# A change to a kernel

A Trainium2 kernel in Tile. Each change is traced through the code before it is run; then its result is given, and at the end why.

## The inputs

From the reference program:

~~~python
D_MODEL = 1024
BATCH = 1
SEQ = 256
DEPTH = 1
HEAD_DIM = 64
FOX_HEADS = 6
DIL_CONFIGS = ((128, 1), (512, 4), (2048, 16))
DIL_HEADS_PER_GROUP = 2
DIL_GROUPS = len(DIL_CONFIGS)
DIL_HEADS = DIL_HEADS_PER_GROUP * DIL_GROUPS
MEM_HEADS = 4
MEM_LEN = 256
FOX_W = FOX_HEADS * HEAD_DIM
DIL_W = DIL_HEADS * HEAD_DIM
MEM_W = MEM_HEADS * HEAD_DIM
N_BRANCHES = 3
QBLK = 128
DBLK = 128
T5_BUCKETS = 32
T5_MAX_EXACT = T5_BUCKETS // 2
T5_MAX_DISTANCE = 2048
N_EXPERTS = 32
TOP_K = 4
D_FF_EXPERT = D_MODEL
SWIGLU_LIMIT = 7.0
SWIGLU_ALPHA = 1.702
EBLK = 128
LN_EPS = 1e-5
DEEPNORM_ALPHA = (2 * DEPTH) ** 0.25
DEEPNORM_BETA = (8 * DEPTH) ** -0.25
OFF_FOX_QKV = 0
OFF_FOX_F = OFF_FOX_QKV + 3 * FOX_W
OFF_DIL_QKV = OFF_FOX_F + FOX_HEADS
OFF_MEM_Q = OFF_DIL_QKV + 3 * DIL_W
OFF_GATES = OFF_MEM_Q + MEM_W
D_IN = OFF_GATES + N_BRANCHES * D_MODEL
kernel_name = 'hybrid_fox_dilated_mem_moe_block'
~~~

The reference program's inputs, by name, type and shape:

~~~text
x: float32 [1, 256, 1024]
mem: float32 [1, 256, 1024]
w_in: float32 [1, 1024, 5638]
b_fgate: float32 [1, 6]
t5_bias: float32 [32, 6]
w_mem_kv: float32 [1, 1024, 512]
w_br_fox: float32 [1, 384, 1024]
w_br_dil: float32 [1, 384, 1024]
w_br_mem: float32 [1, 256, 1024]
w_out: float32 [1, 1024, 1024]
ln1_g: float32 [1, 1024]
ln1_b: float32 [1, 1024]
w_router: float32 [1, 1024, 32]
b_router: float32 [1, 32]
w_exp_in: float32 [1, 32, 1024, 2048]
b_exp_in: float32 [1, 32, 2048]
w_exp_out: float32 [1, 32, 1024, 1024]
b_exp_out: float32 [1, 32, 1024]
ln2_g: float32 [1, 1024]
ln2_b: float32 [1, 1024]
~~~

## The kernel

This version passes the check below. Parts that the changes do not touch are left out, as marked.

~~~python
import math
from contextlib import ExitStack
import numpy as np
import concourse.bass as bass
import concourse.tile as tile
from concourse import mybir
from concourse.bass import ds
from concourse._compat import with_exitstack
F32 = mybir.dt.float32
F32R = mybir.dt.float32r
BF16 = mybir.dt.bfloat16
I32 = mybir.dt.int32
AF = mybir.ActivationFunctionType
ALU = mybir.AluOpType
AX = mybir.AxisListType
PSUM = bass.MemoryType.PSUM
DRAM = bass.MemoryType.DRAM
P = 128
T = 256
D = 1024
KD = D // P
HD = 64
NE = 32
TOPK = 4
C = 64
FF = 1024
NEG = -1e30
ALPHA = 2.0 ** 0.25
EPS = 1e-5
LIMIT = 7.0
SWA = 1.702
SHIFT = 1000.0
DILS = (1, 4, 16)
GB = 2
LASTK = 2
CI, CIO, CSEL, CSUM, CUS, CI2 = 0, 128, 256, 288, 320, 448
CNU, CM, COH, CEND = 448, 704, 960, 1344
# ... lines 38 to 59 left out
def group_rows():
    g = np.zeros((3, 6), np.float32)
    for h in range(6):
        g[h // 2, h] = 1.0
    return g
@with_exitstack
def block_kernel(ctx: ExitStack, tc: tile.TileContext, x, xT, memT, w_in, b_fgate, t5, w_mem_kv, w_br, w_out,
                 ln, ln1c, w_router, b_router, w1, b1, w2, b2, cst, grp, out):
    nc = tc.nc
    kp = lambda ap: ap.rearrange("(k p) f -> p k f", p=P)
    more_, extra_ = [], []
    const = ctx.enter_context(tc.tile_pool(name="const", bufs=1))
    slots = ctx.enter_context(tc.tile_pool(name="slots", bufs=1))
    dram = ctx.enter_context(tc.tile_pool(name="dram", bufs=1, space=DRAM))
    def slot(i, k, f):
        pool = {"m": more_, "e": extra_}.get(i[0], slots)
        pool = pool[0] if isinstance(pool, list) else pool
        t = pool.tile([P, {"m0": 4096}.get(i, 1024 if i[0] == "w" else 2048)], F32, tag=i, name="slot_" + i)
        return t[:, 0:k * f].rearrange("p (k f) -> p k f", k=k)
    c2 = const.tile([P, CI2], F32, name="c2")
    ident, IOTA, SEL = c2[:, CI:CIO], c2[:, CIO:CSEL], c2[:, CSEL:CSUM]
    lnc = const.tile([P, 2, KD], F32, name="lnc")
    place = lambda i, dt, name: const.tile([P, D], dt, tag=f"zn{i}", name=name)
    gate = const.tile([P, 2, NE], F32, name="gate")
    posx = const.tile([P, 2, NE], F32, name="posx")
    gov = const.tile([P, 2, NE], F32, name="gov")
    over = const.tile([P, 1], I32, name="over")
    sel_bf = const.tile([P, NE], BF16, name="sel_bf")
    b1s = const.tile([P, 2 * FF], BF16, name="b1s")
    b2s = const.tile([P, D], BF16, name="b2s")
    lnr = const.tile([C, 512], F32R, name="lnr")
    s = const.tile([P, 2, GB, C], F32R, name="s")
    def places(b):
        for tt in range(2):
            i = nc.vector.tensor_tensor(
                s[:, tt], IOTA[:, None, 0:C].to_broadcast([P, GB, C]),
                posx[:, tt, b * GB:(b + 1) * GB, None].to_broadcast([P, GB, C]), op=ALU.is_equal)
        return i.ins
    pacc_s = ctx.enter_context(ExitStack())
    with ExitStack() as s1:
        s5 = s1.enter_context(ExitStack())
        pp = s5.enter_context(tc.tile_pool(name="pp", bufs=3, space=PSUM))
        s2 = s1.enter_context(ExitStack())
        pa = s2.enter_context(tc.tile_pool(name="pa", bufs=1, space=PSUM))
        at = s2.enter_context(tc.tile_pool(name="at", bufs=2))
        cs = at.tile([P, CEND - CI2], F32, name="cs", bufs=1)
        CONST = lambda a, b: cs[:, a - CI2:b - CI2]
        NU, MASK = CONST(CNU, CM), CONST(CM, COH)
        tab = at.tile([35, 6], F32, name="tab", bufs=1)
        bf_b = at.tile([P, 6], F32, name="bf_b", bufs=1)
        n_raw, n_w = [0], [0]
        FIRST = (("s", 3, 384), ("p", 4, 512)) * 3 + (("pT", 2, 512), ("p", 4, 512), ("pT", 2, 512))
        def split(src, hi, lo):
            k, f = src.shape[1:]
            if n_raw[0] < len(FIRST):
                tag, n, m = FIRST[n_raw[0]]
                w = at.tile([P, 2, m], F32, tag=tag, name="raw", bufs=n).rearrange("p a b -> p (a b)")[:, 0:k * f]
                w = w.rearrange("p (k f) -> p k f", k=k)
            else:
                w = slot(f"w{n_raw[0] % 4}", k, f)
            n_raw[0] += 1
            nc.sync.dma_start(w, src)
            nc.scalar.copy(hi, w)
            nc.vector.tensor_sub(lo, w, hi.bitcast(F32))
        def halves(i):
            v = [slot(i + j, KD, T).rearrange("p (s k) f -> p s k f", s=2) for j in "01"]
            return lambda u, k: v[k // 4][:, u, k % 4].bitcast(F32R), v
        def load_x(v, src, k0, k1):
            k = slice(k0 % 4, k0 % 4 + k1 - k0)
            split(src[:, k0:k1], *(v[k0 // 4][:, u, k].bitcast(F32R) for u in range(2)))
        def weights(src, ring, step=2, before=None):
            pieces = []
            k, f = src.shape[1:]
# ... lines 133 to 148 left out
        EARLY, LATE = (4, 5, 6, 7, 0, 1, 2, 3), (4, 5, 6, 7)
        def product(ps, a, b, ca, cb, ks, first=True, last=True):
            for j, k in enumerate(ks):
                for i, (u, v) in enumerate(((0, 0), (0, 1), (1, 0))):
                    nc.tensor.matmul(ps, a(u, k)[:, ca], b(v, k)[:, cb], start=first and i + j == 0,
                                     stop=last and i == 2 and j == len(ks) - 1)
        def cols(i, n=P):
            return slice(i * n, (i + 1) * n)
        def tokens(xt, w, c0, n, tt, name, ps=None):
            ps = ps or pp.tile([P, 512], F32, tag="pp", name=name)
            product(ps[:, :n], xt, w, cols(tt), slice(c0, c0 + n), range(KD))
            return ps
        def qk(xt, w, c0, n, scale, name, rev=False):
            t = at.tile([P, 3, T], F32, tag="qk", name=name, bufs=4)
            for b in range(n):
                ps = pp.tile([P, 512], F32, tag="pp", name=name)
                product(ps[:, :T], w, xt, slice(c0 + b * P, c0 + (b + 1) * P), slice(0, T), range(KD))
                if rev:
                    nc.vector.tensor_scalar_mul(t[:, b, ::-1], ps[:, :T], 0.125)
                elif scale:
                    nc.scalar.mul(t[:, b, :], ps[:, :T], 0.125)
                else:
                    nc.vector.tensor_copy(t[:, b, :], ps[:, :T])
            return t
# ... lines 173 to 178 left out
        v_m = at.tile([P, 2, 384], F32, tag="v", name="v_m", bufs=3)
        for tt in range(2):
            ps = tokens(mT, wkv, 256, 256, tt, "ps_v", pa.tile([P, 512], F32, tag="po", name="po_v") if tt else None)
# ... lines 182 to 190 left out
        CAUSAL, TURNED, ALL = ((0, 0), (1, 0), (1, 1)), ((0, 0), (0, 1), (1, 0)), ((0, 0), (0, 1), (1, 0), (1, 1))
        def rows(blocks):
            n = [sum(q == i for q, _ in blocks) * P for i in range(2)]
            return (0, n[0]), (n[0], n[0] + n[1])
        def scores(qt_, kt_, pr, blocks, name):
            sc = pa.tile([P, 2, 512], F32, tag="sc", name=name)
            for j in range(2):
                r = slice(j * HD, (j + 1) * HD)
                for q, (a, b) in enumerate(rows(blocks)):
                    nc.tensor.matmul(sc[:, j, a:b], qt_[r, pr, q * P:(q + 1) * P], kt_[r, pr, 0:b - a], start=True, stop=True)
            return sc
        def exps(sc, blocks, bias, name, s=None):
            st = at.tile([P, 3, 4], F32, tag="st", name="st_" + name, bufs=5)
            p = at.tile([P, 2, 512], F32, tag="p", name="p_" + name, bufs=4)
# ... lines 205 to 209 left out
            else:
                if s is None:
                    s = at.tile([P, 2, 384], F32, tag="s", name="s_" + name, bufs=3)
# ... lines 213 to 224 left out
        def weighted(p, blocks, sc4, v, vc, pr, name):
# ... lines 226 to 229 left out
            pT = at.tile([P, 2, 512], F32, tag="pT", name="pT_" + name, bufs=2)
            for j in range(2):
                for q, (a, b) in enumerate(rows(blocks)):
                    nc.vector.tensor_scalar_mul(p[:, j, a:b], p[:, j, a:b], sc4[:, 2 * j + q:2 * j + q + 1])
                pt = pa.tile([P, 512], F32, tag="pt", name="pt_" + name, bufs=2)
# ... lines 235 to 240 left out
            po = pa.tile([P, 512], F32, tag="po", name="po_" + name)
# ... lines 242 to 246 left out
            if blocks is TURNED:
                o = at.tile([P, T], F32, tag="o", name="o_" + name)
# ... lines 249 to 254 left out
        for pr in range(2):
            p, st = exps(scores(q_m, k_m, pr, ALL, "sc_m"), ALL, None, "m")
            rd = at.tile([P, 4], F32, tag="rd", name="rd", bufs=1)
# ... lines 258 to 261 left out
        v_f = at.tile([P, 2, 384], F32, tag="v", name="v_f", bufs=3)
        z = at.tile([P, 4, 2, 6], F32, tag="z", name="z", bufs=1)
        for tt in range(2):
# ... lines 265 to 271 left out
        logf = at.tile([P, 2, 4, NE], F32, tag="logf", name="logf", bufs=1)
        nc.gpsimd.memset(logf, 0.0)
        for tt in range(2):
# ... lines 275 to 279 left out
        pt = pa.tile([P, 512], F32, tag="po", name="po_t")
        nc.tensor.matmul(pt[0:6, :384], tab, CONST(COH, CEND)[0:35], start=True, stop=True)
        tw = at.tile([P, 2, 384], F32, tag="s", name="tw", bufs=3)[0:6, 0]
        nc.vector.tensor_copy(tw, pt[0:6, :384])
        td = dram.tile([6, 384], F32, name="td")
        nc.gpsimd.dma_start(td, tw)
        toep = at.tile([P, 6, T], F32, name="toep", bufs=1)
        toep_load = nc.gpsimd.dma_start(toep, bass.AP(tensor=td.tensor, offset=td.offset, ap=[[1, P], [384, 6], [1, T]]))
        po = pa.tile([P, 512], F32, tag="po", name="po_c")
# ... lines 289 to 291 left out
        ckf = at.tile([P, T], F32, tag="o", name="ckf")
        nc.vector.tensor_copy(ckf, po[:, 0:T])
        ckp = at.tile([P, T], BF16, name="ckp", bufs=1)
        pt = pa.tile([P, 512], F32, tag="pt", name="pt_c", bufs=2)
        for q in range(2):
            nc.tensor.transpose(pt[:, 32 * q:32 * (q + 1)], ckf[0:32, q * P:(q + 1) * P], ident[0:32, 0:32])
        cq = at.tile([P, 64], F32, tag="cq", name="cq", bufs=1)
        nc.vector.tensor_copy(cq, pt[:, 0:64])
        parts(nc.vector, ckf, ckp)
        for pr in range(3):
            dec = at.tile([P, 2, 384], F32, tag="s", name="dec", bufs=3)
            ck = pa.tile([P, 2, T], F32, tag="pt", name="pt_d", bufs=2)
# ... lines 304 to 312 left out
            rd = at.tile([P, 4], F32, tag="rd", name="rd", bufs=1)
            nc.vector.reciprocal(rd, st[:, 2])
            weighted(p, CAUSAL, rd, v_f, pr * P, pr, "f")
        def early_gate(b):
            wg = weights(w_in[f"g{2 * b}"], LATE)
            for m in range(4):
                ps = pp.tile([P, 512], F32, tag="pp", name="ps_g")
                product(ps[:, :T], wg, xTs, cols(m), slice(0, T), range(KD))
                nc.scalar.activation(gate01[:, 4 * b + m], ps[:, :T], AF.Sigmoid)
# ... lines 322 to 324 left out
        v_d = at.tile([P, 2, 384], F32, tag="v", name="v_d", bufs=3)
        dil = []
        lse = at.tile([P, 6, 12], F32, tag="lse", name="lse", bufs=1)
# ... lines 328 to 341 left out
        mg = at.tile([P, 3, 4], F32, tag="mg", name="mg", bufs=1)
# ... lines 343 to 358 left out
        TILES = {"reuse_waits": "tile"}
        s5.close()
        more_.append(ctx.enter_context(tc.tile_pool(name="more", bufs=1, **TILES)))
        p3 = s1.enter_context(tc.tile_pool(name="p3", bufs=2, side="right", **TILES))
        s3 = s1.enter_context(ExitStack())
        s4 = s1.enter_context(ExitStack())
        pg = s4.enter_context(tc.tile_pool(name="pg", bufs=1, **TILES))
        pz = s3.enter_context(tc.tile_pool(name="pz", bufs=8, space=PSUM, **TILES))
        def bank(name):
            return pz.tile([P, 512], F32, tag="z", name=name)
        zT = [place(2 + tt, F32, "zT").rearrange("p (k f) -> p k f", k=KD) for tt in range(2)]
        wsum = p3.tile([P, 2, 4, NE], F32, name="wsum", bufs=1)
        xs = p3.tile([P, 2, D], F32, name="xs", bufs=1)
        nc.gpsimd.dma_start(xs, x.rearrange("(t p) d -> p t d", p=P))
        br_b = p3.tile([P, NE], F32, name="br_b", bufs=1)
        nc.gpsimd.dma_start(br_b, b_router.partition_broadcast(P))
        wrb = p3.tile([P, 2, KD, NE], F32, name="wrb", bufs=1)
        nc.gpsimd.dma_start(wrb[:, 0], kp(w_router))
        us_bf = p3.tile([P, 2, P], BF16, name="us_bf", bufs=1)
# ... lines 378 to 381 left out
        ones = p3.tile([P, P], F32, name="ones", bufs=1)
# ... lines 383 to 386 left out
        rows_ = p3.tile([P, 2, NE], F32, name="rows_", bufs=1)
# ... lines 388 to 404 left out
        for c in range(2):
            gates = [gate01[:, 4 * b:4 * b + 4] for b in range(2)] if c == 0 else []
            for b in range(len(gates), 3):
# ... lines 408 to 412 left out
                g = pg.tile([P, 4, T], F32, tag=f"gt{b}", name=f"gt{b}", bufs=1) if b else slot("h3", 4, T)
# ... lines 414 to 416 left out
            mg_t.append(pg.tile([P, 2, 4, T], F32, tag=f"mg{c}", name=f"mg{c}", bufs=1))
# ... lines 418 to 432 left out
        py = s3.enter_context(tc.tile_pool(name="py", bufs=1, space=PSUM, side="right", **TILES))
        y = [[py.tile([P, 512], F32, tag=f"y{tt}{c}", name=f"y{tt}{c}") for c in range(2)] for tt in range(2)]
        pz = s3.enter_context(tc.tile_pool(name="pr", bufs=2, space=PSUM, **TILES))
        def bank2(name):
            return pz.tile([P, 512], F32, tag="q", name=name)
        ps = bank2("ps_w")
# ... lines 439 to 442 left out
        for k in range(KD - LASTK):
            for tt in range(2):
                for c in range(2):
                    product(y[tt][c], mgT, wo, cols(tt), cols(c, 512), (k,), k == 0, False)
        zero = p3.tile([P, NE], F32, name="zero", bufs=1)
        nc.gpsimd.memset(zero, 0.0)
        st = p3.tile([P, 2, 2, 6], F32, name="st", bufs=1)
        def turn_back(tt, k0, n):
            ps = bank("ps_z")
            for i in range(n):
                nc.tensor.transpose(ps[:, cols(i)], xs[:, tt, cols(k0 + i)], ident)
            nc.scalar.copy(zT[tt][:, k0:k0 + n], ps[:, 0:n * P].rearrange("p (a b) -> p a b", a=n))
        DVE, ACT, POOL = mybir.EngineType.DVE, mybir.EngineType.Activation, mybir.EngineType.Pool
        mask = p3.tile([P, 2, NE], BF16, name="mask", bufs=1)
        mv = [p3.tile([P, 4], F32, tag="mv", name="mv") for tt in range(2)]
        lu = [p3.tile([P, NE], F32, tag="lu", name="lu") for tt in range(2)]
        lg = [p3.tile([P, NE], F32, tag="lg", name="lg") for tt in range(2)]
        m8 = [p3.tile([P, 8], F32, tag="m8", name="m8") for tt in range(2)]
        gt = [p3.tile([P, 3, NE], F32, tag="gt", name="gt") for tt in range(2)]
        sm = [p3.tile([P, 1], F32, tag="sm", name="sm") for tt in range(2)]
        rp = [p3.tile([P, P], F32, tag="rp", name="rp") for tt in range(2)]
        most = p3.tile([P, 1], F32, name="most", bufs=1)
        pr, pl = [None, None], [None, None]
        def last_product(tt, c0, n):
            c = c0 // 512
            product(y[tt][c][:, c0 % 512:c0 % 512 + n], mgT, wo, cols(tt), slice(c0, c0 + n), range(KD - LASTK, KD), False, True)
        def residual_in(tt, c0, n):
            zt = xs[:, tt, c0:c0 + n]
            nc.vector.scalar_tensor_tensor(zt, zt, ALPHA, y[tt][c0 // 512][:, c0 % 512:c0 % 512 + n], op0=ALU.mult, op1=ALU.add)
        def half_stats(tt, c):
            nc.vector.bn_stats(st[:, tt, c], xs[:, tt, cols(c, 512)])
        def variance(tt):
            nc.vector.bn_aggr(mv[tt][:, 0:2], st[:, tt].rearrange("p a b -> p (a b)"))
            nc.vector.tensor_scalar_add(mv[tt][:, 2:3], mv[tt][:, 1:2], EPS)
            nc.scalar.sqrt(mv[tt][:, 2:3], mv[tt][:, 2:3])
        def scale(tt):
            m = mv[tt]
            nc.vector.reciprocal(m[:, 3:4], m[:, 2:3])
            nc.vector.tensor_scalar(m[:, 2:3], m[:, 0:1], m[:, 3:4], -1.0, op0=ALU.mult, op1=ALU.mult)
            nc.vector.scalar_tensor_tensor(lu[tt], rows_[:, 0], m[:, 2:3], rows_[:, 1], op0=ALU.mult, op1=ALU.add)
        def route(tt, ks):
            if ks[0] == 0:
                pr[tt] = bank2("ps_r")
            for k in ks:
                nc.tensor.matmul(pr[tt][32 * (k % 4):32 * (k % 4) + 32, 0:P], wrb[:, 0, k, :], zT[tt][:, k], start=k < 4, stop=k >= 4)
        def logits(tt):
            nc.scalar.copy(rp[tt], pr[tt][:, 0:P])
            pl[tt] = bank2("ps_l")
            nc.tensor.matmul(pl[tt][:, 0:NE], rp[tt], c2[:, CSUM:CUS], start=True, stop=True)
        def choice(tt):
            nc.vector.scalar_tensor_tensor(lg[tt], pl[tt][:, 0:NE], mv[tt][:, 3:4], lu[tt], op0=ALU.mult, op1=ALU.add)
            nc.vector.max(m8[tt], lg[tt])
            g, fourth = gt[tt], m8[tt][:, 3:4]
            nc.vector.tensor_scalar(g[:, 0], lg[tt], fourth, None, op0=ALU.is_gt, op1=ALU.add, accum_out=sm[tt])
            nc.vector.tensor_scalar(g[:, 1], lg[tt], fourth, None, op0=ALU.is_equal)
            nc.vector.tensor_tensor_scan(g[:, 2], g[:, 1], zero, sm[tt], op0=ALU.add, op1=ALU.add)
            nc.vector.scalar_tensor_tensor(g[:, 2], g[:, 2], float(TOPK), g[:, 1], op0=ALU.is_le, op1=ALU.mult)
            nc.vector.tensor_add(mask[:, tt, :], g[:, 0], g[:, 2])
        zn_hi, zn_lo = ([place(2 * i + tt, F32R, n) for tt in range(2)] for i, n in enumerate(("zn_hi", "zn_lo")))
        def normal(tt, cc, eng):
            zn, m = xs[:, tt, cc], mv[tt]
            a = nc.scalar.activation(zn_hi[tt][:, cc], zn, AF.Identity, scale=m[:, 3:4], bias=m[:, 2:3])
            nc.vector.tensor_scalar(zn, zn, m[:, 0:1], m[:, 3:4], op0=ALU.subtract, op1=ALU.mult)
            return a.ins, eng.tensor_sub(zn_lo[tt][:, cc], zn, zn_hi[tt][:, cc].bitcast(F32)).ins
        with tc.manual_schedule(engines={DVE, ACT, POOL}):
# ... lines 508 to 541 left out
            nc.tensor.matmul(ps[:, 2 * NE:3 * NE], us_bf[:, 1, :], mask[:, 0, :], start=True, stop=False)
            nc.tensor.matmul(ps[:, 2 * NE:3 * NE], us_bf[:, 1, :], mask[:, 1, :], start=False, stop=True)
            first = normal(1, cols(0, 256), nc.gpsimd)
            pos = ps[:, 0:2 * NE].rearrange("p (a b) -> p a b", a=2)
            nc.vector.scalar_tensor_tensor(posx, mask, -SHIFT, pos, op0=ALU.mult, op1=ALU.add)
            first += (places(0),)
        with ExitStack() as after:
            for i in first:
                after.enter_context(tc.issue_after(i))
            nc.vector.tensor_reduce(most, ps[:, 2 * NE:3 * NE], axis=AX.X, op=ALU.max)
            nc.vector.tensor_copy(over, most)
# ... lines 553 to 556 left out
            for tt in range(2):
                ex = p3.tile([P, NE], F32, tag="ex", name="ex")
                sx = p3.tile([P, 4], F32, tag="smx", name="smx")
                nc.vector.tensor_scalar_mul(sx[:, 0:1], m8[tt][:, 0:1], -1.0)
                nc.scalar.activation(ex, lg[tt], AF.Exp, bias=sx[:, 0:1])
                nc.vector.scalar_tensor_tensor(ex, ex, 1.0, mask[:, tt, :], op0=ALU.mult, op1=ALU.mult, accum_out=sx[:, 1:2])
                nc.vector.reciprocal(sx[:, 2:3], sx[:, 1:2])
                nc.vector.tensor_scalar_mul(gate[:, tt, :], ex, sx[:, 2:3])
            nc.vector.scalar_tensor_tensor(gov, posx, C - SHIFT, gate, op0=ALU.is_ge, op1=ALU.mult)
        s4.close()
        extra_.append(ctx.enter_context(tc.tile_pool(name="extra", bufs=1, **TILES)))
        s3.close()
        pacc = pacc_s.enter_context(tc.tile_pool(name="pacc", bufs=1, space=PSUM, side="right", **TILES))
        acc = [[pacc.tile([P, 512], F32, tag=f"acc{tt}{c}", name=f"acc{tt}{c}") for c in range(2)] for tt in range(2)]
    with ExitStack() as s1:
        p2 = s1.enter_context(tc.tile_pool(name="p2", bufs=2, side="right", **TILES))
        pw = s1.enter_context(tc.tile_pool(name="pw", bufs=1, space=PSUM, **TILES))
        xe = {}
        def gather(b):
            if b:
                places(b)
            t = p2.tile([P, KD, GB * C], F32, tag="xe", name="xe")
            for k in range(0, KD, 2):
                ps = pw.tile([P, 512], F32, tag="t", name="ps_x")
                mm = None
                for i in range(2):
                    with ExitStack() as after:
                        if mm is not None:
                            after.enter_context(tc.issue_after(mm.ins))
                        for n in range(4):
                            tt, zz = n // 2, (zn_hi, zn_lo)[n % 2]
                            mm = nc.tensor.matmul(ps[:, i * GB * C:(i + 1) * GB * C], zz[tt][:, (k + i) * P:(k + i + 1) * P],
                                                  s[:, tt].rearrange("p a b -> p (a b)"), start=n == 0, stop=n == 3)
                for i in range(2):
                    g, b_ = (lnc[:, j, k + i:k + i + 1] for j in range(2))
                    if b == 0 and k == 0:
                        nc.scalar.activation(t[:, k + i, :], ps[:, i * GB * C:(i + 1) * GB * C], AF.Identity, scale=g, bias=b_)
                    else:
                        nc.vector.tensor_scalar(t[:, k + i, :], ps[:, i * GB * C:(i + 1) * GB * C], g, b_, op0=ALU.mult,
                                                op1=ALU.add)
            xe[b] = t
        seq = [(w1, 0, u) for u in range(8)]
        for e in range(NE):
            seq += [(w1, e + 1, u) for u in range(8)] if e + 1 < NE else []
            seq += [(w2, e, u) for u in range(4)]
        turn = (("h0",), ("h1",), ("h2",), ("m0",), ("m1",), ("x0",), ("x1",), ("o0",), ("o1",), ("h3",), ("e2",), ("e0",), ("w0", "w1"), ("w2", "w3"), ("h4",), ("h5",),
                ("h6",), ("h7",), ("e1",))
        ready, n_s, n_u = [], 0, 0
        def part_of(w, e, u, h):
            if w is w1:
                return kp(w1[e])[:, u, h * FF:(h + 1) * FF]
            if e < NE - 1:
                return kp(w2[e])[:, 2 * u + h]
            k = 4 * (u % 2) + 2 * h
            return kp(w2[e])[:, k:k + 2, u // 2 * 512:(u // 2 + 1) * 512]
        def unit():
            nonlocal n_s, n_u
            if not ready:
                i = turn[n_s % len(turn)]
                n_s += 1
                w, e, u = seq[n_u]
                n = 2 if i == ("m0",) and n_u + 1 < len(seq) else 1
                if len(i) == 2:
                    halves = [slot(j, 1, 1024)[:, 0] for j in i]
                else:
                    t = slot(i[0], 2 * n, 1024)
                    halves = [t[:, j] for j in range(2 * n)]
                if seq[n_u + n - 1][:2] != (w, e) or len(i) == 2 or (w is w2 and e == NE - 1):
                    for j, h in enumerate(halves):
                        src = part_of(*seq[n_u + j // 2], j % 2)
                        nc.sync.dma_start(h.rearrange("p (k f) -> p k f", k=2) if len(src.shape) == 3 else h, src)
                elif n_u > len(seq) - 2 * len(turn):
                    for j in range(n):
                        w, e, u = seq[n_u + j]
                        nc.sync.dma_start(t[:, 2 * j:2 * j + 2],
                                          kp(w1[e])[:, u].rearrange("p (a f) -> p a f", a=2) if w is w1 else
                                          kp(w2[e])[:, 2 * u:2 * u + 2])
                elif w is w1:
                    nc.sync.dma_start(t.rearrange("p (k a) f -> p k (a f)", a=2), kp(w1[e])[:, u:u + n])
                else:
                    nc.sync.dma_start(t, kp(w2[e])[:, 2 * u:2 * u + 2 * n])
                n_u += n
                ready.extend((halves[2 * j], halves[2 * j + 1]) for j in range(n))
            return ready.pop(0)
        def inner(e):
            xt = xe[e // GB]
            s0 = (e % GB) * C
            hp = [pw.tile([P, 512], F32, tag=f"h{i}", name=f"h{i}") for i in range(2)]
            for i in range(2):
                for g in range(2):
                    f0 = i * FF + g * 512
                    nc.tensor.matmul(hp[i][g * C:(g + 1) * C, :], sel_bf[:, e:e + 1].to_broadcast([P, C]),
                                     b1s[:, f0:f0 + 512], start=True, stop=False)
            for k in range(KD):
                wt = unit()
                for i in range(2):
                    for g in range(2):
                        nc.tensor.matmul(hp[i][g * C:(g + 1) * C, :], xt[:, k, s0:s0 + C], wt[i][:, g * 512:(g + 1) * 512],
                                         start=False, stop=k == KD - 1)
            return swiglu(nc, p2, hp[0], hp[1])
        def turned(e, act):
            sg = p2.tile([P, 2, P], F32, tag="sg", name="sg", bufs=1)
            for tt in range(2):
                nc.vector.tensor_scalar(sg[:, tt], IOTA, posx[:, tt, e:e + 1], gate[:, tt, e:e + 1], op0=ALU.is_equal,
                                        op1=ALU.mult)
            ps = pw.tile([P, 512], F32, tag="t", name="ps_s")
            for tt in range(2):
                nc.tensor.transpose(ps[:, tt * P:(tt + 1) * P], sg[:, tt], ident)
            sgT = p2.tile([P, T], F32, tag="sgT", name="sgT")
            nc.scalar.copy(sgT, ps[:, :T])
            ps = pw.tile([P, 512], F32, tag="t", name="ps_a")
            for i in range(4):
                nc.tensor.transpose(ps[:, i * P:(i + 1) * P], act[:, i * P:(i + 1) * P], ident)
            actT = p2.tile([P, 4, P], F32, tag="actT", name="actT")
            nc.scalar.copy(actT, ps.rearrange("p (a b) -> p a b", a=4))
            return sgT, lambda k: actT[:, k % 4, k // 4 * C:(k // 4 + 1) * C]
        def outer(e, act):
            sgT, actT = turned(e, act)
            yp = pw.tile([P, 512], F32, tag="y", name="yp")
            for g in range(2):
                nc.tensor.matmul(yp[g * C:(g + 1) * C, :], sel_bf[:, e:e + 1].to_broadcast([P, C]),
                                 b2s[:, g * 512:(g + 1) * 512], start=True, stop=False)
            for k in range(KD):
                if k % 2 == 0:
                    wt = unit()
                for g in range(2):
                    nc.tensor.matmul(yp[g * C:(g + 1) * C, :], actT(k), wt[k % 2][:, g * 512:(g + 1) * 512], start=False,
                                     stop=k == KD - 1)
            ys = p2.tile([P, 512], F32, tag="ys", name="ys", bufs=1)
            nc.vector.tensor_copy(ys, yp)
            for tt in range(2):
                for g in range(2):
                    r = slice(g * C, (g + 1) * C)
                    nc.tensor.matmul(acc[tt][g], sgT[r, tt * P:(tt + 1) * P], ys[r, :], start=e == 0, stop=False)
        def outer_last(e, act, half):
            sgT, actT = turned(e, act)
            nc.scalar.activation(z2[:, 0, 0:1], sgT[:, 0:1], AF.Sqrt, scale=0.0)
            for g in range(2):
                yp = pw.tile([P, 512], F32, tag=("y", "h0")[g], name="yp")
                nc.tensor.matmul(yp[0:C, :], sel_bf[:, e:e + 1].to_broadcast([P, C]), b2s[:, g * 512:(g + 1) * 512], start=True,
                                 stop=False)
                for k in range(KD):
                    if k % 4 == 0:
                        wt = unit()
                    i = k % 2
                    nc.tensor.matmul(yp[i * C:(i + 1) * C, :], actT(k), wt[k // 2 % 2][:, i * 512:(i + 1) * 512], start=k == 1,
                                     stop=k >= KD - 2)
                ys = p2.tile([P, 512], F32, tag="ys", name="ys", bufs=1)
                nc.scalar.copy(ys, yp)
                for tt in range(2):
                    nc.tensor.matmul(acc[tt][g], sgT[:, tt * P:(tt + 1) * P], ys, start=False, stop=True)
                    if g == 0:
                        half(tt)
        sel_r = p2.tile([C, 8], F32R, name="sel_r", bufs=1)
        nc.gpsimd.tensor_copy(sel_r, c2[0:C, CSUM:CSUM + 8])
        def spread(r, dst):
            for i in range(2):
                for g in range(2):
                    ps = pw.tile([P, 512], F32, tag="ty"[g], name="ps_l")
                    j = 2 * (r + i) + g
                    nc.tensor.matmul(ps, sel_r[:, j:j + 1].to_broadcast([C, P]), lnr, start=True, stop=True)
                    nc.scalar.copy(dst[:, i, g * 512:(g + 1) * 512], ps)
        def residual(tt, g):
            ps = [pw.tile([P, 512], F32, tag=i, name="ps_l") for i in "ty"]
            for i in range(2):
                nc.tensor.matmul(ps[i], sel_r[:, 2 * i + g:2 * i + g + 1].to_broadcast([C, P]), lnr, start=True, stop=True)
            h = p2.tile([P, 512], F32, tag="ys", name="h_rows", bufs=1)
            zh, zl = (z[tt][:, g * 512:(g + 1) * 512].bitcast(F32) for z in (zn_hi, zn_lo))
            nc.vector.tensor_add(h, zh, zl)
            nc.vector.scalar_tensor_tensor(h, h, ALPHA, ps[0], op0=ALU.mult, op1=ALU.mult)
            nc.vector.scalar_tensor_tensor(h, ps[1], ALPHA, h, op0=ALU.mult, op1=ALU.add)
            nc.tensor.matmul(acc[tt][g], ident, h, start=False, stop=False)
        gather(0)
        acts = {0: inner(0)}
        for e in range(NE):
            if e % GB == 0 and e + GB < NE:
                gather(e // GB + 1)
            if 1 <= e <= 4:
                residual((e - 1) // 2, (e - 1) % 2)
            if e + 1 < NE:
                acts[e + 1] = inner(e + 1)
            if e == NE - 2:
                l2 = slot("x1", 2, D)
                spread(2, l2)
            if e < NE - 1:
                outer(e, acts.pop(e))
        z2 = slot("e1", 2, D)
        outp = out.rearrange("(t p) d -> p t d", p=P)
        def statistics(pool):
            return pool.tile([P, 2, 2, 6], F32, tag="st", name="st", bufs=1)
        def last_norm(pool, z, st, last):
            ts, ta = slot("h6", 4, 512), slot("w2", 2, 512)
            mv = [pool.tile([P, 4], F32, tag="mv", name="mv") for tt in range(2)]
            for tt in range(2):
                last(tt)
                nc.vector.bn_aggr(mv[tt][:, 0:2], st[:, tt].rearrange("p a b -> p (a b)"))
                nc.vector.tensor_scalar_add(mv[tt][:, 2:3], mv[tt][:, 1:2], EPS)
                nc.scalar.sqrt(mv[tt][:, 2:3], mv[tt][:, 2:3])
            for tt in range(2):
                nc.vector.reciprocal(mv[tt][:, 3:4], mv[tt][:, 2:3])
                if tt == 0:
                    nc.vector.tensor_scalar(mv[tt][:, 2:3], mv[tt][:, 0:1], mv[tt][:, 3:4], -1.0, op0=ALU.mult, op1=ALU.mult)
                for c in (1, 0):
                    cc = slice(c * 512, (c + 1) * 512)
                    t = ts[:, 2 * tt + c]
                    if tt == 0 and c:
                        t = ta[:, 0]
                        nc.scalar.activation(t, z[tt][c], AF.Identity, scale=mv[tt][:, 3:4], bias=mv[tt][:, 2:3])
                        nc.gpsimd.tensor_mul(t, t, l2[:, 0, cc])
                        nc.gpsimd.tensor_add(t, t, l2[:, 1, cc])
                    else:
                        nc.vector.scalar_tensor_tensor(t, z[tt][c], mv[tt][:, 0:1], l2[:, 0, cc], op0=ALU.subtract,
                                                       op1=ALU.mult)
                        nc.vector.scalar_tensor_tensor(t, t, mv[tt][:, 3:4], l2[:, 1, cc], op0=ALU.mult, op1=ALU.add)
                    (nc.scalar if tt == 0 and c else nc.sync).dma_start(outp[:, tt, cc], t)
        st = statistics(p2)
        with tc.manual_schedule(engines={DVE, ACT}):
            outer_last(NE - 1, acts.pop(NE - 1), lambda tt: nc.vector.bn_stats(st[:, tt, 0], acc[tt][0]))
            last_norm(p2, acc, st, lambda tt: nc.vector.bn_stats(st[:, tt, 1], acc[tt][1]))
            for tt in range(2):
                for c in range(2):
                    nc.scalar.copy(z2[:, tt, c * 512:(c + 1) * 512], acc[tt][c])
    pacc_s.close()
    n_most = nc.values_load(over[0:1, 0:1], min_val=0, max_val=T)
    with tc.If(n_most > C):
        with ExitStack() as s1:
            po = s1.enter_context(tc.tile_pool(name="po", bufs=1))
            pw = s1.enter_context(tc.tile_pool(name="pwo", bufs=1, space=PSUM))
            one1 = po.tile([1, P], F32, name="one1")
            nc.vector.memset(one1, 1.0)
            hT = slot("h5", KD, T)
            for tt in range(2):
                zz = slot("w0", 1, D)[:, 0]
                nc.vector.tensor_add(zz, zn_hi[tt].bitcast(F32), zn_lo[tt].bitcast(F32))
                for k in range(KD):
                    ps = pw.tile([P, 512], F32, tag="t", name="ps_o")
                    nc.tensor.transpose(ps[:, :P], zz[:, k * P:(k + 1) * P], ident)
                    nc.vector.tensor_scalar(hT[:, k, tt * P:(tt + 1) * P], ps[:, :P], lnc[:, 0, k:k + 1],
                                            lnc[:, 1, k:k + 1], op0=ALU.mult, op1=ALU.add)
            with tc.For_i(0, NE, 1) as e:
                wt1 = [slot(i, 1, 2 * FF)[:, 0] for i in ("h0", "h1", "h2", "h3", "h4", "e0", "o0", "o1")]
                for k in range(KD):
                    nc.sync.dma_start(wt1[k], w1[ds(e, 1)].rearrange("a (k p) f -> p (a k) f", p=P)[:, k])
                bt = slot("e2", 1, 2 * FF)[0:1, 0]
                nc.sync.dma_start(bt, b1[ds(e, 1), :])
                bt2 = slot("w1", 1, D)[0:1, 0]
                nc.sync.dma_start(bt2, b2[ds(e, 1), :])
                ge = po.tile([P, 2, 1], F32, name="ge")
                nc.vector.tensor_copy(ge, gov[:, :, ds(e, 1)])
                for tt in range(2):
                    hp = [pw.tile([P, 2, 512], F32, tag=f"h{i}", name=f"ho{i}") for i in range(2)]
# ... lines 808 to 815 left out
                    aT = po.tile([P, KD, P], F32, tag="aT", name="aT")
                    for g in range(2):
                        ps = pw.tile([P, 512], F32, tag="t", name="ps_o")
# ... lines 819 to 821 left out
                    for g in range(2):
                        wt2 = slot("m0", KD, 512)
                        nc.sync.dma_start(wt2, w2[ds(e, 1)].rearrange("a (k p) f -> p (a k) f", p=P)[:, :, g * 512:(g + 1) * 512])
                        yp = pw.tile([P, 512], F32, tag="y", name="yo")
                        nc.tensor.matmul(yp, one1, bt2[:, g * 512:(g + 1) * 512], start=True, stop=False)
                        for k in range(KD):
                            nc.tensor.matmul(yp, aT[:, k, :], wt2[:, k, :], start=False, stop=k == KD - 1)
                        nc.vector.scalar_tensor_tensor(z2[:, tt, g * 512:(g + 1) * 512], yp, ge[:, tt, 0:1],
                                                       z2[:, tt, g * 512:(g + 1) * 512], op0=ALU.mult, op1=ALU.add)
            z = [[z2[:, tt, c * 512:(c + 1) * 512] for c in range(2)] for tt in range(2)]
            st = statistics(po)
            def stats(tt):
                for c in range(2):
                    nc.vector.bn_stats(st[:, tt, c], z[tt][c])
            last_norm(po, z, st, stats)
def parts(eng, x, dst):
    eng.tensor_copy(dst, x)
    eng.tensor_sub(x[64:128], x[64:128], dst[64:128])
    eng.tensor_copy(dst[64:128], x[64:128])
    eng.tensor_sub(x[96:128], x[96:128], dst[96:128])
    eng.tensor_copy(dst[96:128], x[96:128])
def moments(nc, pool, st):
    mv = pool.tile([P, 4], F32, tag="mv", name="mv")
    nc.vector.bn_aggr(mv[:, 0:2], st.rearrange("p a b -> p (a b)"))
    nc.vector.tensor_scalar_add(mv[:, 2:3], mv[:, 1:2], EPS)
    nc.scalar.sqrt(mv[:, 2:3], mv[:, 2:3])
    nc.vector.reciprocal(mv[:, 3:4], mv[:, 2:3])
    return mv
def swiglu(nc, pool, hg, hl):
    act = pool.tile([P, hg.shape[-1]], F32, tag="sw_l", name="sw_l", bufs=1)
    nc.vector.tensor_scalar(act, hl, LIMIT, -LIMIT, op0=ALU.min, op1=ALU.max)
    nc.vector.tensor_scalar_min(hg, hg, LIMIT)
    nc.scalar.activation(hl, hg, AF.Sigmoid, scale=SWA)
    nc.vector.scalar_tensor_tensor(act, act, 1.0, hg, op0=ALU.add, op1=ALU.mult)
    nc.vector.tensor_mul(act, act, hl)
    return act
SPLITS = (("fq", 0, 384), ("fk", 384, 768), ("fv", 768, 1158), ("dq", 1158, 1542), ("dk", 1542, 1926), ("dv", 1926, 2310),
          ("mq", 2310, 2566)) + tuple((f"g{i}", 2566 + 512 * i, 3078 + 512 * i) for i in range(6))
def kernel(**inputs):
    import concourse.bacc as bacc
    from concourse.bass_utils import run_bass_kernel_spmd
    a = {k: np.asarray(v) for k, v in inputs.items()}
# ... lines 864 to 876 left out
    for name, c0, c1 in SPLITS:
        arrays["w_in_" + name] = lay(w_in[:, c0:c1].reshape(KD, P, c1 - c0).transpose(1, 0, 2))
    nc = bacc.Bacc("TRN2", target_bir_lowering=False, num_devices=1)
    t = {n: nc.dram_tensor("in_" + n, v.shape, mybir.dt.from_np(v.dtype), kind="ExternalInput").ap()
         for n, v in arrays.items()}
    out = nc.dram_tensor("out_0", (T, D), F32, kind="ExternalOutput").ap()
    with tile.TileContext(nc) as tc:
        block_kernel(tc, t["x"], t["xT"], t["memT"], {n: t["w_in_" + n] for n, _, _ in SPLITS}, t["b_fgate"], t["t5"],
                     t["w_mem_kv"], t["w_br"], t["w_out"], t["ln"], t["ln1c"],
# ... lines 886 to 889 left out
~~~

## The check

Each version is built for the chip and then run in the instruction-level simulator with its race detector on. The run must end, and the outputs must be finite and agree with the reference within bounds. A version can fail by a data race, a semaphore race, a deadlock, NaN or inf, wrong values, a read of memory that it has not written, or a refusal by the build. The simulator fills memory that was never written with NaN and refuses most reads of bytes that still belong to an earlier tile. Tile gives a tile its slot at its first write; tiles of one tag take their slots in the order in which the code first writes them, while other ready work may be reordered; a deadlock over slots is found when the kernel is built. The race detector takes semaphore waits and drains, with what follows from them, as order. Queue order serves between TensorE's matmuls and transposes, except in the row-tile case below; on another engine it does not order a compute instruction's write after an earlier compute instruction's read, whatever the distance. It also counts as data races, when nothing orders them, two engines on one PSUM bank and 32-partition quadrant, reads included; two matmuls from different row tiles of one tiling mode into one bank and quadrant; and two Pool instructions in which different Q7 cores both read or both write the same 16 partitions, the cores being counted from each operand's start partition. A wait on an engine's compute instruction covers its earlier compute instructions. Most reads of SBUF or PSUM bytes last written under another tensor's name are refused, padding included.

## Change 1, to the kernel above

~~~diff
--- before.py
+++ after.py
@@ -90,10 +90,9 @@
     lnr = const.tile([C, 512], F32R, name="lnr")
     s = const.tile([P, 2, GB, C], F32R, name="s")
     def places(b):
-        for tt in range(2):
-            i = nc.vector.tensor_tensor(
-                s[:, tt], IOTA[:, None, 0:C].to_broadcast([P, GB, C]),
-                posx[:, tt, b * GB:(b + 1) * GB, None].to_broadcast([P, GB, C]), op=ALU.is_equal)
+        i = nc.vector.tensor_tensor(
+            s, IOTA[:, None, None, 0:C].to_broadcast([P, 2, GB, C]),
+            posx[:, :, b * GB:(b + 1) * GB, None].to_broadcast([P, 2, GB, C]), op=ALU.is_equal)
         return i.ins
     pacc_s = ctx.enter_context(ExitStack())
     with ExitStack() as s1:
@@ -452,7 +451,7 @@
             for i in range(n):
                 nc.tensor.transpose(ps[:, cols(i)], xs[:, tt, cols(k0 + i)], ident)
             nc.scalar.copy(zT[tt][:, k0:k0 + n], ps[:, 0:n * P].rearrange("p (a b) -> p a b", a=n))
-        DVE, ACT, POOL = mybir.EngineType.DVE, mybir.EngineType.Activation, mybir.EngineType.Pool
+        PE, DVE, ACT, POOL = (getattr(mybir.EngineType, i) for i in ("PE", "DVE", "Activation", "Pool"))
         mask = p3.tile([P, 2, NE], BF16, name="mask", bufs=1)
         mv = [p3.tile([P, 4], F32, tag="mv", name="mv") for tt in range(2)]
         lu = [p3.tile([P, NE], F32, tag="lu", name="lu") for tt in range(2)]
@@ -572,29 +571,23 @@
         p2 = s1.enter_context(tc.tile_pool(name="p2", bufs=2, side="right", **TILES))
         pw = s1.enter_context(tc.tile_pool(name="pw", bufs=1, space=PSUM, **TILES))
         xe = {}
-        def gather(b):
-            if b:
-                places(b)
-            t = p2.tile([P, KD, GB * C], F32, tag="xe", name="xe")
-            for k in range(0, KD, 2):
-                ps = pw.tile([P, 512], F32, tag="t", name="ps_x")
-                mm = None
-                for i in range(2):
-                    with ExitStack() as after:
-                        if mm is not None:
-                            after.enter_context(tc.issue_after(mm.ins))
-                        for n in range(4):
-                            tt, zz = n // 2, (zn_hi, zn_lo)[n % 2]
-                            mm = nc.tensor.matmul(ps[:, i * GB * C:(i + 1) * GB * C], zz[tt][:, (k + i) * P:(k + i + 1) * P],
-                                                  s[:, tt].rearrange("p a b -> p (a b)"), start=n == 0, stop=n == 3)
-                for i in range(2):
-                    g, b_ = (lnc[:, j, k + i:k + i + 1] for j in range(2))
-                    if b == 0 and k == 0:
-                        nc.scalar.activation(t[:, k + i, :], ps[:, i * GB * C:(i + 1) * GB * C], AF.Identity, scale=g, bias=b_)
-                    else:
-                        nc.vector.tensor_scalar(t[:, k + i, :], ps[:, i * GB * C:(i + 1) * GB * C], g, b_, op0=ALU.mult,
-                                                op1=ALU.add)
-            xe[b] = t
+        def gather(b, tag, c, n):
+            if c == 0:
+                xe[b] = p2.tile([P, KD, GB * C], F32, tag="xe", name="xe")
+            t = xe[b]
+            ps = pw.tile([P, 512], F32, tag=tag, name="ps_x")
+            for i in range(n):
+                for m in range(4):
+                    tt, zz = m // 2, (zn_hi, zn_lo)[m % 2]
+                    nc.tensor.matmul(ps[:, i * GB * C:(i + 1) * GB * C], zz[tt][:, (c + i) * P:(c + i + 1) * P],
+                                     s[:, tt].rearrange("p a b -> p (a b)"), start=m == 0, stop=m == 3)
+            for i in range(n):
+                g, b_ = (lnc[:, j, c + i:c + i + 1] for j in range(2))
+                if i % 2 == 0:
+                    nc.scalar.activation(t[:, c + i, :], ps[:, i * GB * C:(i + 1) * GB * C], AF.Identity, scale=g, bias=b_)
+                else:
+                    nc.vector.tensor_scalar(t[:, c + i, :], ps[:, i * GB * C:(i + 1) * GB * C], g, b_, op0=ALU.mult,
+                                            op1=ALU.add)
         seq = [(w1, 0, u) for u in range(8)]
         for e in range(NE):
             seq += [(w1, e + 1, u) for u in range(8)] if e + 1 < NE else []
@@ -653,25 +646,28 @@
                     for g in range(2):
                         nc.tensor.matmul(hp[i][g * C:(g + 1) * C, :], xt[:, k, s0:s0 + C], wt[i][:, g * 512:(g + 1) * 512],
                                          start=False, stop=k == KD - 1)
-            return swiglu(nc, p2, hp[0], hp[1])
-        def turned(e, act):
+            return hp
+        def placed(e):
             sg = p2.tile([P, 2, P], F32, tag="sg", name="sg", bufs=1)
             for tt in range(2):
                 nc.vector.tensor_scalar(sg[:, tt], IOTA, posx[:, tt, e:e + 1], gate[:, tt, e:e + 1], op0=ALU.is_equal,
                                         op1=ALU.mult)
+            return sg
+        def placed_t(sg):
             ps = pw.tile([P, 512], F32, tag="t", name="ps_s")
             for tt in range(2):
                 nc.tensor.transpose(ps[:, tt * P:(tt + 1) * P], sg[:, tt], ident)
             sgT = p2.tile([P, T], F32, tag="sgT", name="sgT")
             nc.scalar.copy(sgT, ps[:, :T])
+            return sgT
+        def inner_t(act):
             ps = pw.tile([P, 512], F32, tag="t", name="ps_a")
             for i in range(4):
                 nc.tensor.transpose(ps[:, i * P:(i + 1) * P], act[:, i * P:(i + 1) * P], ident)
             actT = p2.tile([P, 4, P], F32, tag="actT", name="actT")
             nc.scalar.copy(actT, ps.rearrange("p (a b) -> p a b", a=4))
-            return sgT, lambda k: actT[:, k % 4, k // 4 * C:(k // 4 + 1) * C]
-        def outer(e, act):
-            sgT, actT = turned(e, act)
+            return lambda k: actT[:, k % 4, k // 4 * C:(k // 4 + 1) * C]
+        def outer(e, actT):
             yp = pw.tile([P, 512], F32, tag="y", name="yp")
             for g in range(2):
                 nc.tensor.matmul(yp[g * C:(g + 1) * C, :], sel_bf[:, e:e + 1].to_broadcast([P, C]),
@@ -684,12 +680,13 @@
                                      stop=k == KD - 1)
             ys = p2.tile([P, 512], F32, tag="ys", name="ys", bufs=1)
             nc.vector.tensor_copy(ys, yp)
+            return ys
+        def scatter(e, ys, sgT):
             for tt in range(2):
                 for g in range(2):
                     r = slice(g * C, (g + 1) * C)
                     nc.tensor.matmul(acc[tt][g], sgT[r, tt * P:(tt + 1) * P], ys[r, :], start=e == 0, stop=False)
-        def outer_last(e, act, half):
-            sgT, actT = turned(e, act)
+        def outer_last(e, actT, sgT, half):
             nc.scalar.activation(z2[:, 0, 0:1], sgT[:, 0:1], AF.Sqrt, scale=0.0)
             for g in range(2):
                 yp = pw.tile([P, 512], F32, tag=("y", "h0")[g], name="yp")
@@ -725,21 +722,34 @@
             nc.vector.tensor_add(h, zh, zl)
             nc.vector.scalar_tensor_tensor(h, h, ALPHA, ps[0], op0=ALU.mult, op1=ALU.mult)
             nc.vector.scalar_tensor_tensor(h, ps[1], ALPHA, h, op0=ALU.mult, op1=ALU.add)
-            nc.tensor.matmul(acc[tt][g], ident, h, start=False, stop=False)
-        gather(0)
-        acts = {0: inner(0)}
-        for e in range(NE):
-            if e % GB == 0 and e + GB < NE:
-                gather(e // GB + 1)
-            if 1 <= e <= 4:
-                residual((e - 1) // 2, (e - 1) % 2)
-            if e + 1 < NE:
-                acts[e + 1] = inner(e + 1)
-            if e == NE - 2:
-                l2 = slot("x1", 2, D)
-                spread(2, l2)
-            if e < NE - 1:
-                outer(e, acts.pop(e))
+            return lambda: nc.tensor.matmul(acc[tt][g], ident, h, start=False, stop=False)
+        with tc.manual_schedule(engines={PE, DVE, ACT}):
+            for i in range(4):
+                gather(0, "ty"[i % 2], 2 * i, 2)
+            hp = inner(0)
+            act = swiglu(nc, p2, *hp)
+            actT = inner_t(act)
+            later = None
+            for e in range(NE - 1):
+                if e % GB == 0 and e + GB < NE:
+                    places(e // GB + 1)
+                sg = placed(e)
+                hp = inner(e + 1)
+                if later:
+                    later()
+                    later = None
+                sgT = placed_t(sg)
+                act = swiglu(nc, p2, *hp)
+                ys = outer(e, actT)
+                actT = inner_t(act)
+                if e // GB + 1 < NE // GB:
+                    gather(e // GB + 1, "h0", e % GB * 4, 4)
+                scatter(e, ys, sgT)
+                if 1 <= e <= 4:
+                    later = residual((e - 1) // 2, (e - 1) % 2)
+                if e == NE - 3:
+                    l2 = slot("x1", 2, D)
+                    spread(2, l2)
         z2 = slot("e1", 2, D)
         outp = out.rearrange("(t p) d -> p t d", p=P)
         def statistics(pool):
@@ -770,8 +780,8 @@
                         nc.vector.scalar_tensor_tensor(t, t, mv[tt][:, 3:4], l2[:, 1, cc], op0=ALU.mult, op1=ALU.add)
                     (nc.scalar if tt == 0 and c else nc.sync).dma_start(outp[:, tt, cc], t)
         st = statistics(p2)
-        with tc.manual_schedule(engines={DVE, ACT}):
-            outer_last(NE - 1, acts.pop(NE - 1), lambda tt: nc.vector.bn_stats(st[:, tt, 0], acc[tt][0]))
+        with tc.manual_schedule(engines={PE, DVE, ACT}):
+            outer_last(NE - 1, actT, placed_t(placed(NE - 1)), lambda tt: nc.vector.bn_stats(st[:, tt, 0], acc[tt][0]))
             last_norm(p2, acc, st, lambda tt: nc.vector.bn_stats(st[:, tt, 1], acc[tt][1]))
             for tt in range(2):
                 for c in range(2):
@@ -849,8 +859,8 @@
     return mv
 def swiglu(nc, pool, hg, hl):
     act = pool.tile([P, hg.shape[-1]], F32, tag="sw_l", name="sw_l", bufs=1)
+    nc.vector.tensor_scalar_min(hg, hg, LIMIT)
     nc.vector.tensor_scalar(act, hl, LIMIT, -LIMIT, op0=ALU.min, op1=ALU.max)
-    nc.vector.tensor_scalar_min(hg, hg, LIMIT)
     nc.scalar.activation(hl, hg, AF.Sigmoid, scale=SWA)
     nc.vector.scalar_tensor_tensor(act, act, 1.0, hg, op0=ALU.add, op1=ALU.mult)
     nc.vector.tensor_mul(act, act, hl)
~~~

### Trace

1. The hunks, in the diff's order.
 - `places`: two `tensor_tensor` calls become one over all of `s` [128,2,2,64], with 4-D broadcast operands.
 - `PE` is added to the engine names.
 - `gather(b, tag, c, n)`: now a part of a block, with columns `c..c+n-1` of `xe[b]`; the PSUM tag is a parameter; evacuation alternates ScalarE and VectorE.
 - `inner` returns `hp`; `turned` splits into `placed`, `placed_t` and `inner_t`; `outer` returns `ys`; `scatter` is separate; `outer_last` takes `actT` and `sgT`.
 - `residual` returns a closure for its matmul into `acc`.
 - The expert loop is rewritten under `manual_schedule` of PE, DVE and ACT; `l2` moves to `e == NE - 3`.
 - The tail is scheduled with PE too.
 - `swiglu`: `tensor_scalar_min` on `hg` now comes first.

2. `places`. Does the larger operand still fit? `s` has 2·2·64 = 256 elements per partition. `IOTA[:, None, None, 0:C]` gives steps 0, 0, 1, and `posx[:, :, 2b:2b+2, None]` gives steps 32, 1, 0. These are three free dimensions each, and the DVE notes of the Trainium skill give the tensor_tensor layout as three 3-D patterns, with partitions taken from dim 0. The output is contiguous. All 256 elements are written as before, and `i.ins` still exists for `first += (places(0),)`. That hunk holds.

3. The prologue. `gather(0, "ty"[i % 2], 2 * i, 2)` for i = 0..3 covers c = 0, 2, 4, 6 with n = 2, hence columns 0..7 of `xe[0]`. Only c = 0 creates the tile. Tags alternate t, y, t, y, each with one buffer; the third call waits for the first call's evacuation, which stands earlier in the ACT and DVE orders. No cycle arises. `inner(0)` then reads `xt[:, k, 0:64]` for k = 0..7, all written.

4. ScalarE and VectorE reading one `ps` bank. The evacuation has `nc.scalar.activation` at even i and `nc.vector.tensor_scalar` at odd i, in one 2 KiB bank. The PSUM page of the Trainium skill counts even reads by two engines in one bank and quadrant as a collision. Both go through one tile, `ps`, and Tile serializes any same-bank pair of two engines within a tensor. That closes the race.

5. The steady loop by hand, with GB = 2. Which columns of `xe` are written before each `inner`?
 - e = 0: `places(1)`; `inner(1)` uses `xe[1 // 2] = xe[0]`, complete. Late in the trip, `gather(1, "h0", 0, 4)` creates `xe[1]` and writes columns 0..3.
 - e = 1: no `places`. `hp = inner(e + 1)` is `inner(2)`, with `xt = xe[2 // GB] = xe[1]` and `s0 = 0`. Its loop is `for k in range(KD)`, so it reads `xt[:, k, 0:64]` for k = 0..7. At that point only columns 0..3 exist.
 - Still e = 1: only after `inner(2)`, `swiglu`, `outer(1)` and `inner_t` comes `gather(e // GB + 1, "h0", e % GB * 4, 4)` = `gather(1, "h0", 4, 4)`, which writes columns 4..7.

6. Can a scheduler move the second gather ahead of `inner(2)`? The dependency between the matmuls of `inner(2)` and the later writes of columns 4..7 is traced in code order, so it is a write after a read, not a read after a write. PE is also listed in `manual_schedule(engines={PE, DVE, ACT})`, which keeps its order. Moreover, `gather(1, "h0", 4, 4)` needs the "h0" bank that `inner(2)` itself holds until `swiglu` is done. So the read precedes the write on every schedule.

7. What do those bytes hold? `xe[1]` is the second tile of tag "xe" (`bufs=2`), hence the second slot and used for the first time. Columns 4..7 are 4·128·4 = 2048 bytes per partition that nothing has written under this name. Pool `p2` is on the right side, where `p3` stood before it closed, so the bytes are either left from an earlier tile, likely a `p3` tile, or never written. In the first case the simulator refuses the read as another tile's bytes; in the second it is a read of unwritten memory, NaN.

8. A middle trip repeats it: e = 3, `inner(4)` reads `xe[2]` in full while columns 4..7 follow at the end of the trip. There the slot holds `xe[0]`'s old bytes. In the last blocks, e = 29 runs `inner(30)` on `xe[15]` before `gather(15, "h0", 4, 4)`. The fault is systematic, one trip too late for the second half.

9. Slots, for an earlier build deadlock. `ys` and `h_rows` share one buffer: `residual` at e = 1 writes `h` after `scatter`, and `later()` at e = 2 reads it before `outer(2)` writes the next `ys`. Tag "t" order at e = 2 is `placed_t`, `inner_t`, `residual`, each evacuated before the next. "h0" goes `inner`, `swiglu`, `gather`. `sgT` has two buffers. `xe[2]` is first written at e = 2 after `xe[0]`'s last reader `inner(1)` at e = 0. No cycle is found.

10. `l2 = slot("x1", 2, D)` at e = 29. One round of `turn` is 19 entries and 20 units, since "m0" yields two. There are 12·32 = 384 units. "x1" is unit 7 of each round, last at 18·20 + 7 = 367. `inner(e + 1)` consumes units 8+12e..15+12e and `outer(e)` 16+12e..19+12e; for e = 29 `outer` ends at 16+348+3 = 367. So the last "x1" unit is read just before `l2` takes the slot, and no later unit asks for it. This closes.

11. The remaining pieces. `acc` opens with `start=e == 0` in `scatter(0)`, and `later()` first runs at e = 2, after it. `swiglu`'s reorder touches different banks, `hg` and `hl`, and leaves the arithmetic as it was. At e = 30 no gather runs, since 30 // 2 + 1 = 16 is not below 16, and `inner_t` supplies `actT` for expert 31. These stand.

12. Weighing. One fault is certain on every schedule: at e = 1, `inner(2)` reads columns 4..7 of `xe[1]` before `gather(1, "h0", 4, 4)` writes them. It would be met as a refused read of stale or unwritten bytes, ahead of any output comparison. NaN further on is the lesser alternative, if the bytes are untouched and the read is let through. The left-out lines do not bear on it. The forecast is a failure by reading memory not yet written.

Verdict before the run: it reads memory that it has not written, or goes out of bounds (chance of passing: 3 in 100).

### Result

The version read memory that it had not written, or went out of bounds.

~~~text
RuntimeError: Attempt to read data for sbuf tensor xe_2938 (id: 307) accessed memory that's potentially conflicting with
  - xs_1543 (line 370, id: 174)
~~~

## Trying a fix

Steps 5 to 7 found this fault: `xe_2938` fits `xe[1]`, whose columns 4..7 `inner(2)` reads too early, and `xs_1543` (line 370, id 174) is the closed `p3` pool's tile behind those bytes. Both halves belong in the even trip, after its `places`.

~~~diff
--- before.py
+++ after.py
@@ -743,6 +743,7 @@
                 ys = outer(e, actT)
                 actT = inner_t(act)
-                if e // GB + 1 < NE // GB:
-                    gather(e // GB + 1, "h0", e % GB * 4, 4)
+                if e % GB == 0 and e + GB < NE:
+                    for i in range(2):
+                        gather(e // GB + 1, f"h{i}", 4 * i, 4)
                 scatter(e, ys, sgT)
                 if 1 <= e <= 4:
~~~

Columns 0..3 and 4..7 of each later `xe` are now written in trips 0, 2, ..., 28, one trip before the block's first `inner`. The added use of "h1" follows `swiglu`'s last read of `hl`, and both banks are evacuated before the next `inner`. No bank or SBUF slot is added. The replaced `xe` had its last reader two trips earlier. A race or wrong value hidden later in the rewritten loop remains the main risk. Chance of passing: 87 in 100.

The patched version passed the check.

The passing run confirms that the read of another tile's bytes is gone and that no second fault met the check; the patched version was not run on a chip. The patch cures the fault. It gives up the spread of one half per trip: even trips gather eight columns, odd trips none. The odd trip's gather could instead stand before its `inner(e + 1)`, which no run tested.

## Why change 1 failed

The check refuses most reads of bytes that still belong to an earlier tile. Before the change, one `gather(b)` call wrote all eight columns of the tile before the block's first `inner`, so no half could be late.

By the code a chip is harmed too (not run): experts 2, 4, ..., 30 would multiply old bytes in half of the contraction, giving wrong values: for expert 2 what `xs` left there, for the others what the tile before in that slot left.

The trace in hindsight. Step 5 decided it, and step 6 rightly ruled out a schedule that moves the gather ahead. Step 7 left open whether the bytes were a `p3` tile's or unwritten; the message settles it as the former. Recounted and sound: 2048 bytes, 384 units, "x1" last at 367 and `outer(29)` ending there. The pass of the patched version agrees with steps 9 to 11, which found no other fault in the rewritten loop. No verdict rested on left-out lines.

To carry over. When a producer is split into parts spread over loop trips, list for each trip which parts exist when the consumer reads the whole tile. Here every second half came one trip too late.
